# A change to a kernel

A Trainium2 kernel in Tile. Each change is traced through the code before it is run; then its result is given, and at the end why.

## The inputs

From the reference program:

~~~python
D_MODEL = 1024
BATCH = 1
SEQ = 512
DEPTH = 2
GRID_W = 64
CTX_LEN = 256
EPS = 1e-6
N_MOD = 9
D_FF = 2816
D_CONV = 512
CONV_W = 3
MLA_HEADS = 8
MLA_NOPE = 64
MLA_ROPE = 32
MLA_V = 64
MLA_Q_RANK = 256
MLA_KV_RANK = 128
MLA_SCALE = (MLA_NOPE + MLA_ROPE) ** -0.5
ROPE_BASE = 10000.0
Q_BLOCK = 128
EVEN_Q_START = 3 * D_CONV
EVEN_KV_START = EVEN_Q_START + MLA_Q_RANK
D_EVEN_IN = EVEN_KV_START + MLA_KV_RANK + MLA_ROPE
D_EVEN_OUT = D_CONV + MLA_HEADS * MLA_V
HGRN_HEADS = 8
HGRN_EXPAND = 128
D_HGRN = HGRN_HEADS * HGRN_EXPAND
HGRN_SCALE = HGRN_EXPAND ** -0.5
HGRN_CHUNK = 64
D_ODD_IN = 5 * D_HGRN
N_EVEN = (DEPTH + 1) // 2
N_ODD = DEPTH // 2
kernel_name = "hybrid_conv_mla_hgrn2_macaron_dit"
_drawn_inputs = setup_inputs
def setup_inputs(seed: int = 0) -> dict:
    key = jax.random.key(seed)
    ks = jax.random.split(key, 22)
    def nrm(k, shape, scale=1.0):
        return jax.random.normal(k, shape, jnp.float32) * scale
    def w(k, shape, fan_in, scale=1.0):
        return nrm(k, shape, scale * fan_in ** -0.5)
    def gain(k, shape):
        return 1.0 + nrm(k, shape, 0.02)
    return {
        "x": nrm(ks[0], (BATCH, SEQ, D_MODEL)),
        "c": nrm(ks[1], (BATCH, D_MODEL)),
        "ctx": nrm(ks[2], (BATCH, CTX_LEN, D_MODEL)),
        "c_ctx": nrm(ks[3], (D_MODEL,)),
        "ada_w": w(ks[4], (DEPTH, D_MODEL, N_MOD * D_MODEL), D_MODEL, 0.5),
        "ada_b": nrm(ks[5], (DEPTH, N_MOD * D_MODEL), 0.02),
        "norm_g": gain(ks[6], (DEPTH, 3, D_MODEL)),
        "ffn_w1": w(ks[7], (DEPTH, 2, D_MODEL, D_FF), D_MODEL),
        "ffn_w3": w(ks[8], (DEPTH, 2, D_MODEL, D_FF), D_MODEL),
        "ffn_w2": w(ks[9], (DEPTH, 2, D_FF, D_MODEL), D_FF),
        "even_w_in": w(ks[10], (N_EVEN, D_MODEL, D_EVEN_IN), D_MODEL),
        "even_conv_w": w(ks[11], (N_EVEN, CONV_W, D_CONV), CONV_W),
        "mla_q_norm_g": gain(ks[12], (N_EVEN, MLA_Q_RANK)),
        "mla_w_uq": w(ks[13], (N_EVEN, MLA_Q_RANK, MLA_HEADS * (MLA_NOPE + MLA_ROPE)), MLA_Q_RANK),
        "mla_kv_norm_g": gain(ks[14], (N_EVEN, MLA_KV_RANK)),
        "mla_w_ukv": w(ks[15], (N_EVEN, MLA_KV_RANK, MLA_HEADS * (MLA_NOPE + MLA_V)), MLA_KV_RANK),
        "even_w_out": w(ks[16], (N_EVEN, D_EVEN_OUT, D_MODEL), D_EVEN_OUT),
        "odd_w_in": w(ks[17], (N_ODD, D_MODEL, D_ODD_IN), D_MODEL),
        "hgrn_lb_logits": nrm(ks[18], (DEPTH, 2, D_HGRN), 0.1),
        "hgrn_g_norm_g": gain(ks[19], (N_ODD, HGRN_EXPAND)),
        "odd_w_out": w(ks[20], (N_ODD, D_HGRN, D_MODEL), D_HGRN),
        "final_norm_g": gain(ks[21], (D_MODEL,)),
    }
def setup_inputs(seed=0):
    import zlib
    import numpy as np
    out = dict(_drawn_inputs(seed))
    spreads = {}
    factors = {'ctx': 4.694,
     'norm_g': 3.933,
     'mla_q_norm_g': 23.147,
     'mla_kv_norm_g': 24.458,
     'hgrn_lb_logits': 3.88,
     'hgrn_g_norm_g': 54.945,
     'final_norm_g': 7.603}
    for name, (base, spread) in spreads.items():
        noise = np.random.default_rng([zlib.crc32(name.encode()), seed]).standard_normal(out[name].shape)
        drawn = base * np.exp(spread * noise) if base else spread * noise
        out[name] = __import__('jax').numpy.asarray(drawn.astype(out[name].dtype))
    for name, factor in factors.items():
        out[name] = (out[name] * factor).astype(out[name].dtype)
    return out
~~~

## The kernel

This version passes the check below. Parts that the changes do not touch are left out, as marked.

~~~python
from contextlib import ExitStack
import numpy as np
import concourse.bass as bass
import concourse.tile as tile
from concourse import mybir
F32 = mybir.dt.float32
F32R = mybir.dt.float32r
I32 = mybir.dt.int32
AF = mybir.ActivationFunctionType
ALU = mybir.AluOpType
AX = mybir.AxisListType
P = 128
D = 1024
KD = 8
SEQ = 512
CTX = 256
TOK = SEQ + CTX
DFF = 2816
NF = DFF // P
EPS = 1e-6
NMOD = 9
HEADS = 8
MLA_SCALE = (64 + 32) ** -0.5
HG_SCALE = 128 ** -0.5
CH2 = [(0, 384), (384, 384)]
CHX = [(0, 512)]
CHX2 = [(0, 256), (256, 256)]
# ... lines 28 to 31 left out
PK_LB = PK_FG + 8
# ... lines 33 to 37 left out
def segs(c0, w):
    out = []
    if c0 < SEQ:
        e = min(c0 + w, SEQ)
        out.append((0, c0, e - c0, 0))
    if c0 + w > SEQ:
# ... lines 44 to 59 stand in the diff
        self.n += 1
        return f"{s}_{self.n}"
    def psum(self, to, **bufs):
        self.psm = {
            tag: to.enter_context(self.tc.tile_pool(
                name=self.name(f"ps{tag}"), bufs=n, reuse_waits="tile", space=bass.MemoryType.PSUM))
            for tag, n in bufs.items()
        }
    def mm_ps(self, tag="mm"):
        return self.psm[tag].tile([P, 512], F32, tag=tag, name=self.name(tag))
    def aux_ps(self):
        return self.psa.tile([P, 512], F32, tag="aux", name=self.name("aux"))
    def unit(self, src, w=1024):
        nc = self.nc
        raw = self.rawp.tile([P, 1024], F32, tag="raw", name=self.name("raw"))
        nc.sync.dma_start(out=raw[:, :w], in_=src)
        hl = self.whl.tile([P, 2, 1024], F32R, tag="whl", name=self.name("whl"))
        self.split(hl[:, 0, :w], hl[:, 1, :w], raw[:, :w])
        return hl
# ... lines 79 to 89 stand in the diff
        self.pk = c.tile([P, PK_N], F32, name="pk")
        nc.sync.dma_start(out=self.pk, in_=t["pk"])
        self.ident = c.tile([P, P], F32, name="ident")
        nc.sync.dma_start(out=self.ident, in_=t["ident"])
        self.xs = [c.tile([P, KD, SEQ], F32, name="xx"), c.tile([P, KD, CTX], F32, name="xc")]
# ... lines 95 to 109 left out
        self.mT = [c.tile([P, 2, 72], F32, name=f"mT{l}") for l in range(2)]
        self.sp = [[c.tile([P, 2, KD], F32, name=f"sp{l}{j}") for j in range(3)] for l in range(2)]
        self.gh = [[c.tile([P, 2, KD], F32, name=f"gh{l}{j}") for j in range(2)] for l in range(2)]
    def load_x(self):
        nc, t = self.nc, self.t
        c = CH2[0][1]
        for k in range(0, KD, 4):
            nc.sync.dma_start(out=self.xs[0][:, k:k + 4, :c], in_=t["xT"][:, k:k + 4, 0:c])
    def load_rest(self):
        nc, t = self.nc, self.t
# ... lines 120 to 128 stand in the diff
        for k in range(KD):
# ... lines 130 to 148 stand in the diff
            nc.vector.tensor_tensor(
                out=self.mT[l][:, cond, b0:b0 + 4 * nq].rearrange("p (g q) -> p g q", g=4),
                in0=ptv[:, cond],
                in1=bias.rearrange("p (g q) -> p g q", g=4),
                op=ALU.add,
            )
    def ada_sp(self, l, j):
        g = self.pk[:, PK_NG + (3 * l + j) * 8:PK_NG + (3 * l + j) * 8 + 8]
        for cond in range(2):
            self.nc.vector.scalar_tensor_tensor(
                out=self.sp[l][j][:, cond, :], in0=self.mT[l][:, cond, (3 * j + 1) * 8:(3 * j + 2) * 8],
                scalar=1.0, in1=g, op0=ALU.add, op1=ALU.mult,
            )
    def ada_gh(self, l, j):
        m = 2 if j == 0 else 8
        self.nc.vector.tensor_scalar(
            out=self.gh[l][j], in0=self.mT[l][:, :, m * 8:(m + 1) * 8], scalar1=0.5, scalar2=None,
            op0=ALU.mult,
        )
    def rstd_bcast(self, acc, w, d):
        nc = self.nc
        nt = w // P
# ... lines 171 to 176 left out
        nc.vector.tensor_scalar(
            out=ms[:, :nt], in0=ss[:, :nt], scalar1=EPS, scalar2=None, op0=ALU.add
        )
        rs = self.small.tile([P, 4], F32, tag="rs", name=self.name("rs"))
# ... lines 181 to 187 stand in the diff
            )
        R = self.aux_ps()
        nc.tensor.matmul(
            R[:, :w], self.ones, dg[:, :nt, :].rearrange("p a b -> p (a b)"), start=True, stop=True
        )
# ... lines 193 to 201 stand in the diff
                )
            if k:
# ... lines 204 to 213 stand in the diff
                    scalar=self.sp[l][j][:, cond, k:k + 1], in1=R[:, off:off + n],
# ... lines 215 to 242 stand in the diff
        n = len(units)
        for c0, w in chunks:
            for d in range(KD):
                ps = self.mm_ps()
                for i, hl in enumerate(units):
                    bH, bL = rhs(i, c0, w)
                    self.mm3(
                        ps[:, :w], hl[:, 0, d * P:(d + 1) * P], hl[:, 1, d * P:(d + 1) * P],
                        bH, bL, i == 0, i == n - 1,
                    )
                for cond, o, m, off in segs(c0, w):
                    xv = self.xs[cond][:, d, o:o + m]
                    nc.vector.scalar_tensor_tensor(
                        out=xv, in0=ps[:, off:off + m], scalar=gate(cond, d), in1=xv,
                        op0=ALU.mult, op1=ALU.add,
# ... lines 258 to 309 stand in the diff
        gate = lambda cond, d: self.mT[0][:, cond, 40 + d:41 + d]
        with ExitStack() as st:
# ... lines 312 to 321 stand in the diff
            self.psum(psA, mm=6)
            with ExitStack() as inner:
                self.whl = pool("whl", 3, inner)
                work = pool("work", 2, inner)
                rope = work.tile([P, SEQ], F32, name="rope", bufs=1)
                nc.sync.dma_start(out=rope[64:128, :], in_=t["rope"])
                raws = [work.tile([P, TOK], F32, tag="latraw", name=f"latraw{i}", bufs=3) for i in range(3)]
                units = [self.unit(t["ein"][12 + i]) for i in range(3)]
                for c0, w in chunks:
                    for i, hl in enumerate(units):
                        ps = self.mm_ps()
                        self.proj(ps[:, :w], hl, u, c0, w)
                        nc.scalar.activation(out=raws[i][:, c0:c0 + w], in_=ps[:, :w], func=AF.Copy)
# ... lines 335 to 349 stand in the diff
                            )
                            self.split(cH[:, i, c0:c0 + w], cL[:, i, c0:c0 + w], tt[:, :w])
                hl = self.unit(t["ein"][15])
                krf = work.tile([P, TOK], F32, tag="qf", name="krf")
# ... lines 354 to 361 left out
                for i in range(4):
# ... lines 363 to 368 left out
                    gc = work.tile([P, TOK], F32, tag="qf", name=self.name("gc"))
# ... lines 370 to 381 left out
                    cv = work.tile([P, TOK], F32, tag="qf", name=self.name("cv"))
# ... lines 383 to 401 left out
                    pending = lambda _, c0, w, a=a: (a[:, 0, c0:c0 + w], a[:, 1, c0:c0 + w])
                self.down([self.unit(t["eout"][3])], pending, chunks, gate)
            (cqH, cqL, ckH, ckL) = lat
            work = pool("work", 2, st)
            inner = st.enter_context(ExitStack())
# ... lines 407 to 425 stand in the diff
                for c0, w in chunks:
                    ps = self.mm_ps()
                    for kt in range(2):
                        s = slice(256 * kt + hc, 256 * kt + hc + P)
# ... lines 430 to 449 left out
            def attend(hp, rng, qk, bT):
# ... lines 451 to 453 left out
                for qT, kT in qk:
                    pt_ = taken("PT", PTs)
                    PT.append(pt_)
                    for i in range(2):
                        q0 = rng * 256 + i * P
                        S = pss.tile([P, 2, 512], F32, tag="S", name=self.name("S"))
# ... lines 460 to 480 left out
                        for k0 in range(0, nk, 3):
# ... lines 482 to 486 left out
                            nc.scalar.activation(
                                out=pt_[:, k0:k0 + n, i * P:(i + 1) * P],
                                in_=pt[:, :n * P].rearrange("p (k q) -> p k q", k=n), func=AF.Copy)
                o = self.mm_ps("o")
                for k, kt in enumerate(kts):
# ... lines 492 to 498 stand in the diff
            hu = self.unit(t["uqk"][0], 768)
            nxt = [project(e, hu) for e in range(2)]
            psA.close()
            psB = st.enter_context(ExitStack())
            self.psum(psB, o=1, mm=1)
            pss = psB.enter_context(tc.tile_pool(
                name="pss", bufs=2, reuse_waits="tile", space=bass.MemoryType.PSUM))
# ... lines 506 to 525 left out
            self.whl = pool("whl", 4, st)
            units = [self.unit(t["eout"][4 + i]) for i in (2, 3, 0, 1)]
            order = [downs[i] for i in (2, 3, 0, 1)]
            self.down(units[:2], lambda i, c0, w: order[i](0, c0, w), chunks[:1], gate, after)
# ... lines 530 to 536 stand in the diff
            self.whl = pool("whl", 3)
            self.psum(st, mm=3, ds=2, o=1)
            one = pool("one", 1)
            work = pool("work", 1)
            lb = one.tile([P, 3, 16], F32, name="lb")
            lo, hi = (self.pk[:, PK_LB + 16 * l:PK_LB + 16 * l + 16] for l in range(2))
# ... lines 543 to 560 left out
            rst = one.tile([P, SEQ], F32, name="rst")
            nc.vector.memset(rst, 1.0)
            nc.vector.memset(rst.rearrange("p (n c) -> p n c", c=64)[:, :, 0:1], 0.0)
            one1 = self.ones[:, 0:1].to_broadcast([P, CTX])
# ... lines 565 to 581 stand in the diff
                for dr in range(2):
                    hl = self.unit(t["oin"][1 + dr, h])
                    for c0, w in CH2:
# ... lines 585 to 589 left out
                hl = self.unit(t["oin"][0, h])
# ... lines 591 to 594 left out
            def project_g(h, z):
                hl = self.unit(t["oin"][3, h])
                ps = self.mm_ps()
# ... lines 598 to 604 stand in the diff
            def gates(h, q, z):
                nc.scalar.activation(out=z[:, :2 * TOK], in_=z[:, :2 * TOK], func=AF.Sigmoid)
# ... lines 607 to 613 stand in the diff
                    nc.scalar.activation(
                        out=b[:, dr, :], in_=zv[:, dr, :], func=AF.Ln, scale=lb[:, 1, col], bias=lb[:, 0, col])
# ... lines 616 to 618 left out
                    for c0, n, r in ((0, SEQ, rst), (SEQ, CTX, one1)):
                        bv = b[:, dr, c0:c0 + n]
                        if dr == 1:
                            bv = bv[:, ::-1]
# ... lines 623 to 638 stand in the diff
                    nc.vector.tensor_tensor(
                        out=ke[:, 0:SEQ].rearrange("p (n c) -> p n c", c=64),
                        in0=kt.rearrange("p (n c) -> p n c", c=64),
# ... lines 642 to 644 left out
            def direction(dr, parts, v, o):
# ... lines 646 to 657 left out
                S = work.tile([P, P], F32, tag="S", name=self.name("S"), bufs=4)
# ... lines 659 to 677 left out
                for i, n in enumerate(order):
# ... lines 679 to 682 left out
                    if i < 7:
                        nS = work.tile([P, P], F32, tag="S", name=self.name("S"), bufs=4)
                        nc.vector.scalar_tensor_tensor(
# ... lines 686 to 694 stand in the diff
                ms = self.small.tile([P, 4], F32, tag="ms", name=self.name("ms"))
                nc.vector.tensor_scalar(
# ... lines 697 to 703 stand in the diff
                pt = self.aux_ps()
                for p in range(4):
                    sl = slice(p * P, (p + 1) * P)
# ... lines 707 to 713 stand in the diff
                return work.tile([P, 2 * TOK + SEQ], F32, tag="z", name=self.name("z"), bufs=2)
            zs, qs, vs, ready = {}, {}, {}, {}
# ... lines 716 to 725 left out
            for h in range(HEADS):
                v = vs[h // 2][:, :, (h % 2) * P:(h % 2 + 1) * P]
                o = self.mm_ps("o")
                for dr in range(2):
                    direction(dr, ready[h][dr], v, o)
                if h in late:
                    project_g(h, zs[h])
# ... lines 733 to 739 stand in the diff
                    vs[h // 2 + 1] = values(h // 2 + 1)
                if h + 2 < HEADS:
# ... lines 742 to 746 left out
    def final(self):
        nc, t = self.nc, self.t
        y = []
# ... lines 750 to 800 stand in the diff
def _cols(a):
    return a.reshape(-1, P).T
# ... lines 803 to 835 left out
    last = np.concatenate([np.zeros((D, 64), np.float32), kr, kr[:, partner]], 1)
# ... lines 837 to 873 left out
~~~

## The check

Each version is built for the chip and then run in the instruction-level simulator with its race detector on. The run must end, and the outputs must be finite and agree with the reference within bounds. A version can fail by a data race, a semaphore race, a deadlock, NaN or inf, wrong values, a read of memory that it has not written, or a refusal by the build. The simulator fills memory that was never written with NaN and refuses most reads of bytes that still belong to an earlier tile. Tile gives a tile its slot at its first write; tiles of one tag take their slots in the order in which the code first writes them, while other ready work may be reordered; a deadlock over slots is found when the kernel is built.

## Change 1, to the kernel above

~~~diff
--- before.py
+++ after.py
@@ -44,16 +44,23 @@
         s = max(c0, SEQ)
         out.append((1, s - SEQ, c0 + w - s, s - c0))
     return out
+class Input:
+    def __init__(self, b):
+        self.t = [[b.slot([P, 2, TOK], F32R, f"u{z}") for _ in range(4)] for z in "HL"]
+    def hi(self, k, c0, w):
+        return self.t[0][k // 2][:, k % 2, c0:c0 + w]
+    def lo(self, k, c0, w):
+        return self.t[1][k // 2][:, k % 2, c0:c0 + w]
 class Builder:
     def __init__(self, tc, t, stack):
         self.tc, self.nc, self.t = tc, tc.nc, t
         nc = self.nc
         pool = lambda name, bufs, **k: stack.enter_context(tc.tile_pool(name=name, bufs=bufs, **k))
         self.const = pool("const", 1)
-        self.upool = pool("u", 2)
+        self.upool = pool("u", 14)
         self.rawp = pool("raw", 3)
         self.small = pool("small", 3)
-        self.tmp = pool("tmp", 2)
+        self.tmp = pool("tmp", 7)
         self.psa = pool("psa", 2, space=bass.MemoryType.PSUM)
         self.n = 0
     def name(self, s):
@@ -79,11 +86,11 @@
     def split(self, hi, lo, src):
         self.nc.scalar.activation(out=hi, in_=src, func=AF.Copy)
         self.nc.vector.tensor_tensor(out=lo, in0=src, in1=hi.bitcast(F32), op=ALU.subtract)
-    def mm3(self, out, aH, aL, bH, bL, start, stop):
-        nc = self.nc
-        nc.tensor.matmul(out, aH, bH, start=start, stop=False)
-        nc.tensor.matmul(out, aH, bL, start=False, stop=False)
-        nc.tensor.matmul(out, aL, bH, start=False, stop=stop)
+    def mm3(self, out, aH, aL, bH, bL, start, stop, more=False):
+        nc = self.nc
+        nc.tensor.matmul(out, aH, bH, start=start, stop=False, skip_group_check=more)
+        nc.tensor.matmul(out, aH, bL, start=False, stop=False, skip_group_check=more)
+        nc.tensor.matmul(out, aL, bH, start=False, stop=stop, skip_group_check=more)
     def setup(self):
         nc, t = self.nc, self.t
         c = self.const
@@ -120,9 +127,8 @@
         c = CH2[0][1]
         nc.sync.dma_start(out=self.xs[0][:, :, c:], in_=t["xT"][:, :, c:SEQ])
         nc.sync.dma_start(out=self.xs[1], in_=t["xT"][:, :, SEQ:TOK])
-    def ada_round(self, l, r, ps=None):
+    def ada_round(self, l, col, ncol, ps=None):
         nc, t = self.nc, self.t
-        ncol = 2048 if r < 4 else 1024
         w = ncol // 4
         nq = w // P
         ps = self.aux_ps() if ps is None else ps
@@ -130,19 +136,20 @@
             for c0 in range(0, ncol, 1024):
                 raw = self.adap.tile([P, 1024], F32, tag="ada", name=self.name("ada"))
                 nc.sync.dma_start(
-                    out=raw, in_=t["ada_w"][l, k * P:(k + 1) * P, 2048 * r + c0:2048 * r + c0 + 1024])
+                    out=raw, in_=t["ada_w"][l, k * P:(k + 1) * P, col + c0:col + c0 + 1024])
                 for i in range(1024 // w):
                     g = c0 // w + i
                     nc.tensor.matmul(
                         ps[32 * g:32 * g + 32, :w], self.sc[:, k, :], raw[:, i * w:(i + 1) * w],
                         start=(k == 0), stop=(k == KD - 1),
                     )
-        sb = self.tmp.tile([P, 512], F32, tag="acc", name=self.name("adasb"))
+                yield
+        sb = self.tmp.tile([P, 512], F32, tag="t", name=self.name("adasb"))
         nc.vector.tensor_copy(sb[:, :w], ps[:, :w])
-        pt = self.aux_ps() if l + r else self.mm_ps()
+        pt = self.aux_ps() if l + col else self.mm_ps()
         for q in range(nq):
             nc.tensor.transpose(pt[:, q * P:(q + 1) * P], sb[:, q * P:(q + 1) * P], self.ident)
-        b0 = 16 * r
+        b0 = col // P
         ptv = pt[:, :w].rearrange("p (q g c) -> p c g q", q=nq, g=4)
         bias = self.pk[:, PK_ADAB + 72 * l + b0:PK_ADAB + 72 * l + b0 + 4 * nq]
         for cond in range(2):
@@ -181,7 +188,7 @@
         nc.gpsimd.tensor_tensor(
             out=rs[:, :nt], in0=ms[:, :nt], in1=self.neghalf[:, :nt], op=ALU.pow
         )
-        dg = self.tmp.tile([P, 4, P], F32, tag="diag", name=self.name("diag"))
+        dg = self.tmp.tile([P, 4, P], F32, tag="diag", name=self.name("diag"), bufs=1)
         for i in range(nt):
             nc.vector.tensor_scalar(
                 out=dg[:, i, :], in0=self.ident, scalar1=rs[:, i:i + 1], scalar2=None, op0=ALU.mult
@@ -193,9 +200,9 @@
         return R
     def norm_stats(self, c0, w):
         nc = self.nc
-        acc = self.tmp.tile([P, 512], F32, tag="acc", name=self.name("acc"))
+        acc = self.tmp.tile([P, 512], F32, tag="t", name=self.name("acc"))
         for k in range(KD):
-            dst = acc if k == 0 else self.tmp.tile([P, 512], F32, tag="sq", name=self.name("sq"))
+            dst = acc if k == 0 else self.tmp.tile([P, 512], F32, tag="t", name=self.name("sq"))
             for cond, o, n, off in segs(c0, w):
                 nc.scalar.activation(
                     out=dst[:, off:off + n], in_=self.xs[cond][:, k, o:o + n], func=AF.Square
@@ -204,10 +211,10 @@
                 eng = nc.vector if k == KD - 1 else nc.gpsimd
                 eng.tensor_tensor(out=acc[:, :w], in0=acc[:, :w], in1=dst[:, :w], op=ALU.add)
         return self.rstd_bcast(acc, w, D)
-    def norm_apply(self, l, j, c0, w, R, uH, uL):
+    def norm_apply(self, l, j, c0, w, R, u):
         nc = self.nc
         for k in range(KD):
-            tt = self.tmp.tile([P, 512], F32, tag="nt", name=self.name("nt"))
+            tt = self.tmp.tile([P, 512], F32, tag="t", name=self.name("nt"))
             for cond, o, n, off in segs(c0, w):
                 nc.vector.scalar_tensor_tensor(
                     out=tt[:, off:off + n], in0=self.xs[cond][:, k, o:o + n],
@@ -215,28 +222,27 @@
                     op0=ALU.mult, op1=ALU.mult,
                 )
                 shift = self.mT[l][:, cond, 3 * j * 8 + k:3 * j * 8 + k + 1]
-                h = uH[:, k, c0 + off:c0 + off + n]
+                h = u.hi(k, c0 + off, n)
                 nc.scalar.activation(out=h, in_=tt[:, off:off + n], func=AF.Identity, bias=shift)
                 nc.vector.scalar_tensor_tensor(
-                    out=uL[:, k, c0 + off:c0 + off + n], in0=tt[:, off:off + n], scalar=shift,
+                    out=u.lo(k, c0 + off, n), in0=tt[:, off:off + n], scalar=shift,
                     in1=h.bitcast(F32), op0=ALU.add, op1=ALU.subtract,
                 )
-    def new_u(self):
-        return [self.upool.tile([P, KD, TOK], F32R, tag="u", name=self.name(f"u{z}")) for z in "HL"]
+    def slot(self, shape, dtype, name):
+        return self.upool.tile(shape, dtype, tag="u", name=self.name(name))
     def norm(self, l, j):
         u = []
         def after(c0, w):
             R = self.norm_stats(c0, w)
             if not u:
-                u.extend(self.new_u())
-            self.norm_apply(l, j, c0, w, R, *u)
+                u.append(Input(self))
+            self.norm_apply(l, j, c0, w, R, u[0])
         return u, after
     def proj(self, out, hl, u, c0, w):
-        uH, uL = u
         for k in range(KD):
             self.mm3(
                 out, hl[:, 0, k * P:(k + 1) * P], hl[:, 1, k * P:(k + 1) * P],
-                uH[:, k, c0:c0 + w], uL[:, k, c0:c0 + w], k == 0, k == KD - 1,
+                u.hi(k, c0, w), u.lo(k, c0, w), k == 0, k == KD - 1,
             )
     def down(self, units, rhs, chunks, gate, after=None):
         nc = self.nc
@@ -258,52 +264,222 @@
                     )
             if after is not None:
                 after(c0, w)
-    def ffn(self, l, s, u, after, chunks=CH2, fill=(), ends=None, before=None):
+    def t_(self, w):
+        return self.tmp.tile([P, 512], F32, tag="t", name=self.name("t"))[:, :w]
+    def halves(self, l, j, chs):
+        T = {}
+        def after(c0, w, R=None):
+            R = self.norm_stats(c0, w) if R is None else R
+            if not T:
+                T["f"] = [self.slot([P, 4, w], F32, "Tf") for _ in range(4)]
+                for n in ("11", "21", "1", "2", "22"):
+                    T[n] = [self.slot([P, 4, w], F32R, f"T{n}{z}") for z in "HL"]
+            (self.halves_first if c0 == 0 else self.halves_second)(l, j, c0, w, R, T)
+        return T, after
+    def modulated(self, l, j, k, c0, w, R, out):
+        nc = self.nc
+        tt = self.t_(w)
+        for cond, o, n, off in segs(c0, w):
+            nc.vector.scalar_tensor_tensor(
+                out=tt[:, off:off + n], in0=self.xs[cond][:, k, o:o + n],
+                scalar=self.sp[l][j][:, cond, k:k + 1], in1=R[:, off:off + n], op0=ALU.mult, op1=ALU.mult,
+            )
+            nc.scalar.activation(
+                out=out[:, off:off + n], in_=tt[:, off:off + n], func=AF.Identity,
+                bias=self.mT[l][:, cond, 3 * j * 8 + k:3 * j * 8 + k + 1])
+    def halves_first(self, l, j, c0, w, R, T):
+        for k in range(KD):
+            n, kk = ("11", k) if k < 4 else ("21", k - 4)
+            f = T["f"][k // 4][:, kk, :]
+            self.modulated(l, j, k, c0, w, R, f)
+            self.split(T[n][0][:, kk, :], T[n][1][:, kk, :], f)
+    def halves_second(self, l, j, c0, w, R, T):
+        nc = self.nc
+        b11, b21, b12, b22 = [[t[:, k, :] for k in range(4)] for t in T.pop("f")]
+        sub = lambda out, a, b: nc.gpsimd.tensor_tensor(out=out, in0=a, in1=b, op=ALU.subtract)
+        put = lambda n, k, f: self.split(T[n][0][:, k, :], T[n][1][:, k, :], f)
+        f = []
+        for k in range(4):
+            self.modulated(l, j, k, c0, w, R, b12[k])
+            f.append(self.t_(w))
+            sub(f[k], b12[k], b11[k])
+            put("1", k, f[k])
+        for k in range(4):
+            self.modulated(l, j, k + 4, c0, w, R, b22[k])
+            sub(f[k], b22[k], f[k])
+            put("2", k, f[k])
+            sub(f[k], b21[k], f[k])
+        T["3"] = [self.slot([P, 4, w], F32R, f"T3{z}") for z in "HL"]
+        for k in range(4):
+            f3 = self.t_(w)
+            sub(f3, b22[k], b12[k])
+            put("3", k, f3)
+            put("22", k, b22[k])
+        T["4"] = [self.slot([P, 4, w], F32R, f"T4{z}") for z in "HL"]
+        for k in range(4):
+            put("4", k, f[k])
+    def pair(self, src, f0):
+        out = []
+        for f in (f0, f0 + 1):
+            raw = self.rawp.tile([P, 1024], F32, tag="raw", name=self.name("raw"))
+            self.nc.sync.dma_start(out=raw, in_=src[f])
+            out.append(raw)
+        return out
+    def block(self, src):
+        hl = self.whl.tile([P, 2, 512], F32R, tag="whl", name=self.name("whl"))
+        self.split(hl[:, 0, :], hl[:, 1, :], src)
+        return hl
+    def seven(self, raws, T, w, step):
+        nc = self.nc
+        (a11, a12), (a21, a22) = [(r[:, :512], r[:, 512:]) for r in raws]
+        made = {}
+        def S(n, a, b, op):
+            if n not in made:
+                made[n] = self.sums.tile([P, 512], F32, tag="S", name=self.name("S"))
+                nc.gpsimd.tensor_tensor(out=made[n], in0=a, in1=b, op=op)
+            return made[n]
+        def left(n):
+            if n == 1:
+                return S(1, a21, a22, ALU.add)
+            if n == 2:
+                return S(2, S(1, a21, a22, ALU.add), a11, ALU.subtract)
+            if n == 3:
+                return S(3, a11, a21, ALU.subtract)
+            return S(4, a12, S(2, None, None, None), ALU.subtract)
+        src = {
+            "11": lambda: a11, "1": lambda: left(1), "2": lambda: left(2), "3": lambda: left(3),
+            "21": lambda: a12, "22": lambda: left(4), "4": lambda: a22,
+        }
+        def product(n, ps, start=True):
+            hl = self.block(src[n]())
+            tH, tL = T[n]
+            for k in range(4):
+                sl = slice(k * P, (k + 1) * P)
+                self.mm3(
+                    ps[:, :w], hl[:, 0, sl], hl[:, 1, sl], tH[:, k, :], tL[:, k, :], start and k == 0, k == 3,
+                    not start)
+            step()
+        return product
+    def up(self, product, w, put, head):
+        nc = self.nc
+        add = lambda out, a, b: nc.vector.tensor_tensor(out=out, in0=a, in1=b, op=ALU.add)
+        c = self.mm_ps()
+        product("1", c)
+        b = self.mm_ps()
+        product("2", b)
+        U = self.t_(w)
+        add(U, head, b[:, :w])
+        d = self.mm_ps()
+        product("3", d)
+        V = self.t_(w)
+        add(V, U, c[:, :w])
+        product("22", c, False)
+        add(V, V, d[:, :w])
+        put(1, 1, V)
+        V = self.t_(w)
+        add(V, U, c[:, :w])
+        put(0, 1, V)
+        product("4", d, False)
+        add(U, U, d[:, :w])
+        put(1, 0, U)
+    def up_head(self, product, w, put):
+        a = self.mm_ps()
+        product("11", a)
+        keep = self.t_(w)
+        self.nc.scalar.activation(out=keep, in_=a[:, :w], func=AF.Copy)
+        product("21", a, False)
+        put(0, 0, a[:, :w])
+        return keep
+    def down2(self, items, c, chs, gate, after=None, step=None):
+        nc = self.nc
+        c0, w = chs[c]
+        for d in range(KD):
+            ps = self.mm_ps()
+            sl = slice((d % 4) * P, (d % 4) * P + P)
+            for i, (hl, g) in enumerate(items):
+                hl = hl[d // 4]
+                self.mm3(
+                    ps[:, :w], hl[:, 0, sl], hl[:, 1, sl], g[c][:, 0, :], g[c][:, 1, :], i == 0, i == len(items) - 1)
+            for cond, o, m, off in segs(c0, w):
+                xv = self.xs[cond][:, d, o:o + m]
+                nc.vector.scalar_tensor_tensor(
+                    out=xv, in0=ps[:, off:off + m], scalar=gate(cond, d), in1=xv, op0=ALU.mult, op1=ALU.add)
+            if step and d % 2:
+                step()
+        if after is not None:
+            after(c0, w)
+    def ffn(self, l, s, T, after, chs=CH2, fill=()):
         nc, t = self.nc, self.t
         fill = list(fill)
         gate = lambda cond, d: self.gh[l][s][:, cond, d:d + 1]
-        pending = None
-        G = 2
+        w = chs[0][1]
+        NG = NF // 2
+        def steps(todo):
+            for f in todo:
+                yield from f() or ()
+        todo = steps(fill)
+        turns = [0]
+        def step(every=3):
+            turns[0] += 1
+            if turns[0] % every == 0:
+                next(todo, None)
         with ExitStack() as st:
             self.psum(st, mm=6)
-            self.whl = st.enter_context(self.tc.tile_pool(name=self.name("whl"), bufs=7, reuse_waits="tile"))
-            gp = st.enter_context(self.tc.tile_pool(name=self.name("g"), bufs=4, reuse_waits="tile"))
+            pool = lambda name, bufs: st.enter_context(
+                self.tc.tile_pool(name=self.name(name), bufs=bufs, reuse_waits="tile"))
+            self.whl = pool("whl", 10 if not fill else 9)
+            gp = pool("g", 6)
+            self.sums = pool("sums", 3 if not fill else 2)
             if fill:
-                self.adap = st.enter_context(
-                    self.tc.tile_pool(name=self.name("ada"), bufs=5, reuse_waits="tile"))
-            ahead = {}
-            if before is not None:
-                ahead = {w: self.unit(t[w][l, s, 0]) for w in ("w1", "w3")}
-                before()
-            for f0 in range(0, NF, G):
-                last = f0 + G == NF
-                chs = (ends or chunks) if f0 == 0 else chunks
-                w1, w3 = [
-                    [ahead.pop(w) if w in ahead else self.unit(t[w][l, s, f]) for f in range(f0, f0 + G)]
-                    for w in ("w1", "w3")
-                ]
-                g = [
-                    gp.tile([P, 2, TOK], F32R, tag="g", name=self.name("g")) for _ in range(G)
-                ]
-                for c0, w in chs:
-                    for i in range(G):
-                        p1, p3 = self.mm_ps(), self.mm_ps()
-                        self.proj(p1[:, :w], w1[i], u, c0, w)
-                        sl = self.tmp.tile([P, 512], F32, tag="sq", name=self.name("sl"))
-                        nc.scalar.activation(out=sl[:, :w], in_=p1[:, :w], func=AF.Silu)
-                        self.proj(p3[:, :w], w3[i], u, c0, w)
-                        nc.vector.tensor_tensor(out=sl[:, :w], in0=sl[:, :w], in1=p3[:, :w], op=ALU.mult)
-                        self.split(g[i][:, 0, c0:c0 + w], g[i][:, 1, c0:c0 + w], sl[:, :w])
-                if pending is not None and not last:
-                    self.down(*pending, chunks, gate)
-                w2 = [self.unit(t["w2"][l, s, f]) for f in range(f0, f0 + G)]
-                rhs = lambda i, c0, w, g=g: (g[i][:, 0, c0:c0 + w], g[i][:, 1, c0:c0 + w])
+                self.adap = pool("ada", 2)
+            pending = None
+            def w2(n):
+                out = []
+                for r in self.pair(t["w2"][l, s], 2 * n):
+                    out.append([self.block(r[:, :512]), self.block(r[:, 512:])])
+                return out
+            for n in range(NG):
+                last = n == NG - 1
+                g = [[None, None] for _ in range(2)]
+                sl = {}
+                def first(i, c, x):
+                    y = x if x.space != bass.MemoryType.PSUM else self.t_(w)
+                    nc.scalar.activation(out=y, in_=x, func=AF.Silu)
+                    sl[i, c] = y
+                def second(i, c, x):
+                    y = sl[i, c]
+                    nc.vector.tensor_tensor(out=y, in0=y, in1=x, op=ALU.mult)
+                    self.split(g[i][c][:, 0, :], g[i][c][:, 1, :], y)
+                def room():
+                    for c in range(2):
+                        for i in range(2):
+                            g[i][c] = gp.tile([P, 2, w], F32R, tag="g", name=self.name("g"))
+                often = lambda: step(2 if n < 2 and not l + s else 3)
+                p1 = self.seven(self.pair(t["w1"][l, s], 2 * n), T, w, often)
+                if n == 0:
+                    room()
+                    h1 = self.up_head(p1, w, first)
+                    p3 = self.seven(self.pair(t["w3"][l, s], 0), T, w, often)
+                    h3 = self.up_head(p3, w, second)
+                    self.up(p1, w, first, h1)
+                    self.up(p3, w, second, h3)
+                else:
+                    self.up(p1, w, first, self.up_head(p1, w, first))
+                    items = [(hl, gg) for hl, gg in zip(w2(n - 1), pending)]
+                    self.down2(items, 0, chs, gate, step=step)
+                    if not last:
+                        self.down2(items, 1, chs, gate, step=step)
+                    room()
+                    p3 = self.seven(self.pair(t["w3"][l, s], 2 * n), T, w, often)
+                    self.up(p3, w, second, self.up_head(p3, w, second))
                 if last:
-                    both = lambda i, c0, w, a=pending[1], b=rhs: a(i, c0, w) if i < G else b(i - G, c0, w)
-                    self.down(pending[0] + w2, both, ends or chunks, gate, after)
-                pending = (w2, rhs)
-                if fill:
-                    fill.pop(0)()
+                    now = [(hl, gg) for hl, gg in zip(w2(n), g)]
+                    self.down2(now, 0, chs, gate, after)
+                    items = [(hl, gg) for hl, gg in zip(w2(n - 1), pending)]
+                    self.down2(now + items, 1, chs, gate, after)
+                pending = g
+            for _ in todo:
+                pass
     def even_mixer(self, u, after):
         nc, t, tc = self.nc, self.t, self.tc
         chunks = CH2
@@ -312,10 +488,11 @@
             def pool(name, bufs, to):
                 return to.enter_context(tc.tile_pool(name=self.name(name), bufs=bufs, reuse_waits="tile"))
             one = pool("one", 1, st)
-            kTs = [one.tile([P, 2, TOK], F32R, name=f"kT{i}") for i in range(4)]
-            lat = [one.tile([P, n, TOK], F32R, name=f"lat{i}") for i, n in enumerate((2, 2, 1, 1))]
+            kTs = [self.slot([P, 2, TOK], F32R, "kT") for _ in range(4)]
+            lat = [self.slot([P, 2, TOK], F32R, "lat") for _ in range(2)]
+            lat += [one.tile([P, 1, TOK], F32R, name=f"lat{i}") for i in range(2)]
             def rotate(f, rope):
-                a = self.tmp.tile([P, SEQ], F32, tag="acc", name=self.name("rop"))
+                a = self.tmp.tile([P, SEQ], F32, tag="t", name=self.name("rop"))
                 nc.vector.tensor_tensor(out=a[64:128, :], in0=f[64:128, 0:SEQ], in1=rope[64:128, :], op=ALU.mult)
                 nc.vector.tensor_tensor(out=f[64:96, 0:SEQ], in0=a[64:96, :], in1=a[96:128, :], op=ALU.add)
             psA = st.enter_context(ExitStack())
@@ -335,15 +512,15 @@
                 for which, gcol, d, raw in ((0, PK_QG, 256, raws[:2]), (2, PK_KVG, 128, raws[2:])):
                     cH, cL = lat[which], lat[which + 1]
                     for c0, w in chunks:
-                        acc = self.tmp.tile([P, 512], F32, tag="acc", name=self.name("acc"))
+                        acc = self.tmp.tile([P, 512], F32, tag="t", name=self.name("acc"))
                         for i, r in enumerate(raw):
-                            dst = acc if i == 0 else self.tmp.tile([P, 512], F32, tag="sq", name=self.name("sq"))
+                            dst = acc if i == 0 else self.tmp.tile([P, 512], F32, tag="t", name=self.name("sq"))
                             nc.scalar.activation(out=dst[:, :w], in_=r[:, c0:c0 + w], func=AF.Square)
                             if i:
                                 nc.vector.tensor_tensor(out=acc[:, :w], in0=acc[:, :w], in1=dst[:, :w], op=ALU.add)
                         R = self.rstd_bcast(acc, w, d)
                         for i, r in enumerate(raw):
-                            tt = self.tmp.tile([P, 512], F32, tag="nt", name=self.name("nt"))
+                            tt = self.tmp.tile([P, 512], F32, tag="t", name=self.name("nt"))
                             nc.vector.scalar_tensor_tensor(
                                 out=tt[:, :w], in0=r[:, c0:c0 + w], scalar=self.pk[:, gcol + i:gcol + i + 1],
                                 in1=R[:, :w], op0=ALU.mult, op1=ALU.mult,
@@ -407,19 +584,18 @@
             self.whl = pool("whl", 2, inner)
             qp = pool("qp", 3, inner)
             uv = self.unit(t["uv"], 512)
-            slot = self.upool.tile([P, 8, TOK], F32, tag="u", name="slotA")
-            V = slot[:, 0:4, :].rearrange("p a b -> p (a b)").rearrange("p (k c) -> p k c", k=6)
-            prs = [slot[:, 4 + i, :] for i in range(2)]
-            qfs = [slot[:, 6 + i, :] for i in range(2)]
-            slot = self.upool.tile([P, 24, 256], F32, tag="u", name="slotB")
-            PTs = [slot[:, 6 * i:6 * i + 6, :] for i in range(3)]
-            rope = slot[:, 18:20, :].rearrange("p a b -> p (a b)")
+            V = [self.slot([P, 3, 512], F32, "V") for _ in range(2)]
+            prs, qfs = [
+                [x[:, i, :] for i in range(2)] for x in (self.slot([P, 2, TOK], F32, n) for n in ("pr", "qf"))
+            ]
+            PTs = [self.slot([P, 6, 256], F32, "PT") for _ in range(3)]
+            rope = self.slot([P, 3, 512], F32, "rope")[:, 0, :]
             nc.sync.dma_start(out=rope[64:128, :], in_=t["rope"])
             for i in range(6):
                 ps = self.mm_ps()
                 sl = slice(i * P, (i + 1) * P)
                 self.mm3(ps, ckH[:, 0, sl], ckL[:, 0, sl], uv[:, 0, :512], uv[:, 1, :512], True, True)
-                nc.scalar.activation(out=V[:, i, :], in_=ps, func=AF.Copy)
+                nc.scalar.activation(out=V[i // 3][:, i % 3, :], in_=ps, func=AF.Copy)
             def project(h, hu):
                 hc = (h % 2) * P
                 qf = qfs[h % 2]
@@ -492,7 +668,7 @@
                     for e in range(2):
                         c = (2 * hp + e) * 64
                         nc.tensor.matmul(
-                            o[64 * e:64 * e + 64, :256], V[:, kt, c:c + 64], PT[e][:, k, :],
+                            o[64 * e:64 * e + 64, :256], V[kt // 3][:, kt % 3, c:c + 64], PT[e][:, k, :],
                             start=k == 0, stop=k == nk - 1)
                 q0 = rng * 256
                 self.split(bT[:, 0, q0:q0 + 256], bT[:, 1, q0:q0 + 256], o[:, :256])
@@ -530,7 +706,6 @@
             self.down(units, lambda i, c0, w: order[i](0, c0, w), chunks[1:], gate, after)
     def odd_mixer(self, u, after):
         nc, t, tc = self.nc, self.t, self.tc
-        uH, uL = u
         with ExitStack() as st:
             pool = lambda name, bufs: st.enter_context(
                 tc.tile_pool(name=self.name(name), bufs=bufs, reuse_waits="tile"))
@@ -565,17 +740,20 @@
             attm = [one.tile([P, 4, P], F32, name=f"attm{i}") for i in range(2)]
             for a in attm:
                 nc.vector.memset(a, 0.0)
+            vs_ = [self.slot([P, 6, 256], F32, "v") for _ in range(2)]
+            b_, ke_ = [self.slot([P, 2, TOK], F32, n) for n in ("b", "ke")]
+            ys_ = [self.slot([P, 2, SEQ], F32R, "y") for _ in range(2)]
             gate = lambda cond, d: self.mT[1][:, cond, 40 + d:41 + d]
             def values(hp):
-                v = work.tile([P, 6, 256], F32, tag="v", name=self.name("v"), bufs=2)
+                v = vs_[hp % 2]
                 hls = [self.unit(t["oi"][hp, i]) for i in range(2)]
                 for i in range(6):
                     ps = self.mm_ps()
-                    sl = slice(i * P, (i + 1) * P)
                     for k in range(KD):
                         hl, c = hls[k // 4], slice((k % 4) * 256, (k % 4) * 256 + 256)
                         self.mm3(
-                            ps[:, :256], uH[:, k, sl], uL[:, k, sl], hl[:, 0, c], hl[:, 1, c], k == 0, k == KD - 1)
+                            ps[:, :256], u.hi(k, i * P, P), u.lo(k, i * P, P), hl[:, 0, c], hl[:, 1, c], k == 0,
+                            k == KD - 1)
                     nc.scalar.activation(out=v[:, i, :], in_=ps[:, :256], func=AF.Copy)
                 return v
             def project(h, z):
@@ -598,7 +776,7 @@
                 self.proj(ps, hl, u, 0, SEQ)
                 nc.scalar.activation(out=z[:, 2 * TOK:], in_=ps, func=AF.Copy)
             def gate_g(z):
-                sg = self.tmp.tile([P, SEQ], F32, tag="nt", name=self.name("sg"))
+                sg = self.tmp.tile([P, SEQ], F32, tag="t", name=self.name("sg"))
                 nc.scalar.activation(out=sg, in_=z[:, 2 * TOK:], func=AF.Sigmoid)
                 nc.vector.tensor_tensor(out=z[:, 2 * TOK:], in0=z[:, 2 * TOK:], in1=sg, op=ALU.mult)
             late = (HEADS - 2, HEADS - 1)
@@ -607,7 +785,7 @@
                 if h not in late:
                     gate_g(z)
                 zv = z[:, :2 * TOK].rearrange("p (d t) -> p d t", d=2)
-                b = work.tile([P, 2, TOK], F32, tag="b", name=self.name("b"))
+                b = b_
                 out = []
                 for dr in range(2):
                     col = slice(dr * 8 + h, dr * 8 + h + 1)
@@ -623,16 +801,16 @@
                         nc.vector.tensor_tensor_scan(bv, r, bv, 0.0, ALU.mult, ALU.add)
                 for dr in range(2):
                     last = TOK - 1 if dr == 0 else SEQ
-                    qt = self.tmp.tile([P, SEQ], F32, tag="acc", name=self.name("qt"))
+                    qt = self.tmp.tile([P, SEQ], F32, tag="t", name=self.name("qt"))
                     nc.scalar.activation(out=qt, in_=b[:, dr, 0:SEQ], func=AF.Exp)
                     dec = work.tile([P, 8], F32, tag="dec", name=self.name("dec"), bufs=4)
                     ends = qt.rearrange("p (n c) -> p n c", c=64)[:, :, 63 if dr == 0 else 0]
                     nc.vector.tensor_copy(dec, ends)
                     nc.vector.tensor_tensor(out=qt, in0=qt, in1=q, op=ALU.mult)
-                    kt = self.tmp.tile([P, SEQ], F32, tag="sq", name=self.name("kt"))
+                    kt = self.tmp.tile([P, SEQ], F32, tag="t", name=self.name("kt"))
                     nc.scalar.activation(out=kt, in_=b[:, dr, 0:SEQ], func=AF.Exp, scale=-1.0)
                     nc.vector.tensor_tensor(out=kt, in0=kt, in1=zv[:, dr, 0:SEQ], op=ALU.mult)
-                    ke = work.tile([P, TOK], F32, tag="ke", name=self.name("ke"), bufs=2)
+                    ke = ke_[:, dr, :]
                     nc.scalar.activation(
                         out=ke[:, SEQ:], in_=b[:, dr, SEQ:], func=AF.Exp, scale=-1.0, bias=b[:, dr, last:last + 1])
                     nc.vector.tensor_tensor(out=ke[:, SEQ:], in0=ke[:, SEQ:], in1=zv[:, dr, SEQ:], op=ALU.mult)
@@ -686,9 +864,9 @@
                             out=nS, in0=S, scalar=dec[:, n:n + 1], in1=ds[n % 2][:, (n // 2) * P:(n // 2 + 1) * P],
                             op0=ALU.mult, op1=ALU.add)
                         S = nS
-            def readout(o, sg):
+            def readout(o, sg, y):
                 ss = self.small.tile([P, 4], F32, tag="ss", name=self.name("ss"))
-                og = self.tmp.tile([P, 512], F32, tag="nt", name=self.name("og"))
+                og = self.tmp.tile([P, 512], F32, tag="t", name=self.name("og"))
                 for p in range(4):
                     sl = slice(p * P, (p + 1) * P)
                     nc.scalar.activation(out=og[:, sl], in_=o[:, sl], func=AF.Square, accum_out=ss[:, p:p + 1])
@@ -697,7 +875,7 @@
                     out=ms, in0=ss, scalar1=1.0 / P, scalar2=EPS, op0=ALU.mult, op1=ALU.add)
                 rs = self.small.tile([P, 4], F32, tag="rs", name=self.name("rs"))
                 nc.gpsimd.tensor_tensor(out=rs, in0=ms, in1=self.neghalf[:, :4], op=ALU.pow)
-                on = self.tmp.tile([P, 512], F32, tag="nt", name=self.name("on"))
+                on = self.tmp.tile([P, 512], F32, tag="t", name=self.name("on"))
                 for p in range(4):
                     sl = slice(p * P, (p + 1) * P)
                     nc.scalar.activation(out=on[:, sl], in_=o[:, sl], func=AF.Copy, scale=rs[:, p:p + 1])
@@ -707,7 +885,6 @@
                     nc.tensor.transpose(pt[:, sl], on[:, sl], self.ident)
                 nc.vector.scalar_tensor_tensor(
                     out=sg, in0=pt, scalar=self.pk[:, PK_GN:PK_GN + 1], in1=sg, op0=ALU.mult, op1=ALU.mult)
-                y = work.tile([P, 2, SEQ], F32R, tag="y", name=self.name("y"), bufs=2)
                 self.split(y[:, 0, :], y[:, 1, :], sg)
                 return lambda _, c0, w: (y[:, 0, c0:c0 + w], y[:, 1, c0:c0 + w])
             def new_z():
@@ -733,7 +910,7 @@
                     gate_g(zs[h])
                 if h == HEADS - 1:
                     self.down(*downs.pop(0), CHX, gate)
-                rhs = readout(o, zs[h][:, 2 * TOK:])
+                rhs = readout(o, zs[h][:, 2 * TOK:], ys_[h % 2])
                 if h + 1 < HEADS:
                     ready[h + 1] = gates(h + 1, qs[h + 1], zs[h + 1])
                 if h % 2 == 0 and h + 2 < HEADS:
@@ -750,51 +927,53 @@
         def after(c0, w):
             R = self.norm_stats(c0, w)
             if not y:
-                y.append(self.upool.tile([P, KD, TOK], F32, tag="u", name="y"))
+                y.extend(self.slot([P, 2, TOK], F32, "y") for _ in range(4))
             for k in range(KD):
                 nc.vector.scalar_tensor_tensor(
-                    out=y[0][:, k, c0:c0 + w], in0=self.xs[0][:, k, c0:c0 + w],
+                    out=y[k // 2][:, k % 2, c0:c0 + w], in0=self.xs[0][:, k, c0:c0 + w],
                     scalar=self.pk[:, PK_FG + k:PK_FG + k + 1], in1=R[:, :w], op0=ALU.mult, op1=ALU.mult)
-                if k % 4 == 3:
-                    nc.sync.dma_start(out=t["out"][:, k - 3:k + 1, c0:c0 + w], in_=y[0][:, k - 3:k + 1, c0:c0 + w])
+                if k % 2:
+                    nc.sync.dma_start(out=t["out"][:, k - 1:k + 1, c0:c0 + w], in_=y[k // 2][:, :, c0:c0 + w])
         return after
     def run(self):
-        nc = self.nc
         self.setup()
         self.load_x()
-        u = self.new_u()
-        def before():
+        T, apply = self.halves(0, 0, CH2)
+        with ExitStack() as st:
+            self.psum(st, mm=2)
+            self.adap = st.enter_context(self.tc.tile_pool(name="ada0", bufs=8, reuse_waits="tile"))
             R = self.norm_stats(*CH2[0])
-            self.ada_round(0, 0, self.mm_ps())
+            for _ in self.ada_round(0, 0, 2048, self.mm_ps()):
+                pass
             self.load_rest()
             self.ada_sp(0, 0)
-            self.norm_apply(0, 0, *CH2[0], R, *u)
-            self.norm_apply(0, 0, *CH2[1], self.norm_stats(*CH2[1]), *u)
-        def r(l, i):
-            return lambda: self.ada_round(l, i)
-        def derive():
-            self.ada_gh(0, 1)
-            for j in range(3):
-                self.ada_sp(1, j)
-            for j in range(2):
-                self.ada_gh(1, j)
-            for j in (1, 2):
-                self.ada_sp(0, j)
-        def first():
-            self.ada_round(0, 1)
+            apply(*CH2[0], R)
+            apply(*CH2[1])
+        def rounds(l, first):
+            for col in range(first, NMOD * D, 2048):
+                yield lambda col=col: self.ada_round(l, col, min(2048, NMOD * D - col))
+        def gate():
+            yield from self.ada_round(0, 2048, 1024)
             self.ada_gh(0, 0)
-        fill = [first] + [r(0, i) for i in (2, 3, 4)] + [r(1, i) for i in range(5)] + [derive]
+        def derive(l):
+            def f():
+                self.ada_gh(l, 1)
+                for j in range(1 - l, 3):
+                    self.ada_sp(l, j)
+                if l:
+                    self.ada_gh(1, 0)
+            return f
         nxt, after = self.norm(0, 1)
-        self.ffn(0, 0, u, after, fill=fill, before=before)
-        u, (nxt, after) = nxt, self.norm(0, 2)
-        self.even_mixer(u, after)
-        u, (nxt, after) = nxt, self.norm(1, 0)
-        self.ffn(0, 1, u, after)
+        self.ffn(0, 0, T, after, fill=[gate, *rounds(0, 3072), derive(0)])
+        u, (nxt, after) = nxt, self.halves(0, 2, CH2)
+        self.even_mixer(u[0], after)
+        u, (nxt, after) = nxt, self.halves(1, 0, CH2)
+        self.ffn(0, 1, u, after, fill=[*rounds(1, 0), derive(1)])
         u, (nxt, after) = nxt, self.norm(1, 1)
         self.ffn(1, 0, u, after)
-        u, (nxt, after) = nxt, self.norm(1, 2)
-        self.odd_mixer(u, after)
-        self.ffn(1, 1, nxt, self.final(), CHX, ends=CHX2)
+        u, (nxt, after) = nxt, self.halves(1, 2, CHX2)
+        self.odd_mixer(u[0], after)
+        self.ffn(1, 1, nxt, self.final(), CHX2)
 def body(tc, t):
     with ExitStack() as stack:
         Builder(tc, t, stack).run()
~~~

### Trace

1. The diff, in order.
 - `Input` replaces two [P, 8, TOK] tiles by eight [P, 2, TOK] slots. `upool` goes 2 to 14 bufs. `tmp` goes to 7 with one tag "t", and "diag" has 1 buf.
 - `mm3` gains `more`, passed as `skip_group_check`.
 - `ada_round` takes `col, ncol` and becomes a generator.
 - `norm_apply`, `norm` and `proj` use `u.hi`/`u.lo`.
 - New: `halves*`, `pair`, `block`, `seven`, `up`, `up_head`, `down2`. `ffn` now does seven products in place of eight on 2x2 blocks.
 - Even mixer: kT, two lat, V, pr, qf, PT and rope move to slots. Odd mixer: v, b, ke and y move to slots.
 - `final` writes four y slots, and `run` is reordered.

2. Algebra. Left: S1=a21+a22, S2=S1-a11, S3=a11-a21, S4=a12-S2. Right: T1=b12-b11, T2=b22-T1, T3=b22-b12. Is T4's sign wrong? `sub(f[k], b21[k], f[k])` gives b21-T2, the negative of the usual T4, so the last product is added: `add(U, U, d[:, :w])`. In `up`, U=P(11)+P(2). `V=U+c` is traced before `product("22", c, False)`, then d is added, giving C22. The second V is U+c with "22" in it, giving C12. d gains "4", giving C21. `put(1,1)`, `put(0,1)`, `put(1,0)` agree, and `up_head` gives C11 by a11·b11+a12·b21. Weight columns 0:512 are k 0..3, so a11/a12 pair with `T["f"][0]`/`[1]`. The values are right.

3. PSUM. A product finishes with stop, is read, and is then extended with start=False. The Trainium skill's PSUM page says has_written bits last until a first_mm matmul in that bank and quadrant, and that a synchronised read in mid-group is allowed. Each mm tile is [P, 512] F32, a whole bank, so no other group's start clears it. Banks: mm=6 plus aux 2 is 8; in `run`, 2 plus 2. In `up`, c, b and d are live, plus a head tile or two: at most 5. `add` has one PSUM operand.

4. Slots of tag "u", 6144 bytes each. For w=384, [P,4,384] F32 is 6144. `halves` first needs f(4)+11+21+1+2 = 12 tiles. T3 and T22 add four, making 16; b11's last read is `sub(f[k], b12[k], b11[k])` and b21's is `sub(f[k], b21[k], f[k])`, both before T3's first write, so 14. T4 follows the loop that last reads b12 and b22: 14 again. It fits exactly.

5. Do other holders overlap? `Input` takes 8 in `self.down2(now, 0, chs, gate, after)`, when every T product has been issued. Even mixer: u 8 + kT 4 + lat 2 = 14. Then V 2, pr, qf, PT 3 and rope make 8, replacing u, whose projections precede them. The next T begins in `after`, where the earlier u already needed all of the attention slots freed. Odd mixer: u 8 + v 2 + b + ke + y 2 = 14. At its last down, chunk 0, the new T takes f0, f1, 11 and 21, 6 slots, with only y still held. Lines 742 to 746 are left out, so the chunks there are not seen; the old `ends=CHX2` in the following FFN is consistent with halves.

6. Tag "t", 7 slots. After p1: sl00, sl11, sl01 and U (as sl10), 4. p3 adds keep, giving 5; sl00 goes at `second(0,0)`, then U and V keep it at 5. `adasb` may add one: 6. `halves_second` holds four f plus tt or f3. Room remains.

7. `rawp` has 3 and n=0 has two pairs open: raws 1, 2 (w1) and 3, 4 (w3). Can raw 4 block for ever? `up_head(p3)` reads only a11 and a12, in raw 3. `up(p1)` needs raws 1 and 2, and raw 1 is released after S4 is formed. No instruction before that reads raw 4, and ready ada loads, of another tag, may pass its load. `up(p3)` then reads raw 4. No cycle.

8. `sums` with 2: S1 and S2 live; S3 takes S1's slot; S4 reads S2 and takes S3's after its block. Enough. `g` with 6: trips n=1..9 run both `down2` before p3 writes new g. In the last trip chunk 0's two are freed, so 2+4=6. `whl`: the last trip holds 4+4=8 of 9.

9. Is `fill` drained before its results are read? FFN(0,0): 8+3·16=56 yields, so the 57th next runs `derive(0)`. n=0: turns 1..14, every second one, 7 nexts. p1 of n=1: turns 16, 18, 20, total 10. `gate` finishes at the 9th, before the first `down2` reads gh. The two `down2` turns 24, 27 make 12; p3 makes 16 at turn 36. n=2..9 adds 176 turns, 58 nexts: 74, above 57.

10. FFN(0,1): 4·16+8=72 yields, 73 nexts, at turn 219. n=0 has 14 turns, n=1..9 198, so 212; p1 of n=10 is 213..219. The 73rd falls on its final product, before `after` reads sp[1][0]. This closes with no turn to spare inside p1, though `down2` and p3 would still give a few.

11. `ada_round` columns: `b0 = col // P`. 2048 gives 16 and 1024 columns give 8 entries, exactly `ada_gh`'s 16:24. 3072, 5120, 7168 fill to 72. Round 0 gives shift 0:8 and scale 8:16, read by `ada_sp(0, 0)`.

12. Space in `ffn` with fill. Old: whl 57344 + g 24576 + ada 20480 = 102400. New: 36864 + 18432 + 4096 + 8192 = 67584. `upool` rises by 36864 to 86016 and tmp stays 16384, so the peak rises 2048. Visible: 86016 + raw 12288 + tmp 16384 + ffn 67584 = 182272; xs 24576 makes 206848. The constants left out seem a few KiB, against about 212992 usable; tight, but the full total cannot be formed. FFN without fill: 40960+18432+6144=65536, less. Even mixer: 36864 leaves `one`, net zero. Odd mixer: 32768 leaves, net +4096; its total is not visible.

13. Remaining uses: ys_, b_, ke_ and vs_ are single tiles rewritten per head, with write-after-read tracked by Tile, and ke has one half per direction as before. `y[k // 2]` is sent after its odd k. `x.space` on a slice is a builder attribute not printed here.

14. Forecast: no printed line gives a fault. The riskiest access is the read of mT and sp in `after` at the end of FFN(0,1), closed by `turns[0] % every == 0` reaching 73 nexts at turn 219. The remaining doubt is the tight SBUF total. The version is expected to pass.

Verdict before the run: it passes the check (chance of passing: 77 in 100).

### Result

The version passed the check.

## Why change 1 passed

A near version read memory that it had not written, or went out of bounds:

~~~text
RuntimeError: Attempt to read data for sbuf tensor gh00_100 (id: 24) accessed memory that's uninitialized
~~~

From that version to this one (the hunks that bear on the fault; 2 others are left out):

~~~diff
--- before.py
+++ after.py
@@ -128,7 +128,6 @@
         nc.sync.dma_start(out=self.xs[0][:, :, c:], in_=t["xT"][:, :, c:SEQ])
         nc.sync.dma_start(out=self.xs[1], in_=t["xT"][:, :, SEQ:TOK])
-    def ada_round(self, l, r, ps=None):
+    def ada_round(self, l, col, ncol, ps=None):
         nc, t = self.nc, self.t
-        ncol = 2048 if r < 4 else 1024
         w = ncol // 4
         nq = w // P
@@ -138,5 +137,5 @@
                 raw = self.adap.tile([P, 1024], F32, tag="ada", name=self.name("ada"))
                 nc.sync.dma_start(
-                    out=raw, in_=t["ada_w"][l, k * P:(k + 1) * P, 2048 * r + c0:2048 * r + c0 + 1024])
+                    out=raw, in_=t["ada_w"][l, k * P:(k + 1) * P, col + c0:col + c0 + 1024])
                 for i in range(1024 // w):
                     g = c0 // w + i
@@ -148,8 +147,8 @@
         sb = self.tmp.tile([P, 512], F32, tag="t", name=self.name("adasb"))
         nc.vector.tensor_copy(sb[:, :w], ps[:, :w])
-        pt = self.aux_ps() if l + r else self.mm_ps()
+        pt = self.aux_ps() if l + col else self.mm_ps()
         for q in range(nq):
             nc.tensor.transpose(pt[:, q * P:(q + 1) * P], sb[:, q * P:(q + 1) * P], self.ident)
-        b0 = 16 * r
+        b0 = col // P
         ptv = pt[:, :w].rearrange("p (q g c) -> p c g q", q=nq, g=4)
         bias = self.pk[:, PK_ADAB + 72 * l + b0:PK_ADAB + 72 * l + b0 + 4 * nq]
@@ -331,5 +330,5 @@
         self.split(hl[:, 0, :], hl[:, 1, :], src)
         return hl
-    def seven(self, raws, T, w):
+    def seven(self, raws, T, w, step):
         nc = self.nc
         (a11, a12), (a21, a22) = [(r[:, :512], r[:, 512:]) for r in raws]
@@ -360,4 +359,5 @@
                     ps[:, :w], hl[:, 0, sl], hl[:, 1, sl], tH[:, k, :], tL[:, k, :], start and k == 0, k == 3,
                     not start)
+            step()
         return product
     def up(self, product, w, put, head):
@@ -419,6 +419,9 @@
                 yield from f() or ()
         todo = steps(fill)
-        per = 0
-        step = lambda: next(todo, None)
+        turns = [0]
+        def step(every=3):
+            turns[0] += 1
+            if turns[0] % every == 0:
+                next(todo, None)
         with ExitStack() as st:
             self.psum(st, mm=6)
@@ -452,9 +455,10 @@
                         for i in range(2):
                             g[i][c] = gp.tile([P, 2, w], F32R, tag="g", name=self.name("g"))
-                p1 = self.seven(self.pair(t["w1"][l, s], 2 * n), T, w)
+                often = lambda: step(2 if n < 2 and not l + s else 3)
+                p1 = self.seven(self.pair(t["w1"][l, s], 2 * n), T, w, often)
                 if n == 0:
                     room()
                     h1 = self.up_head(p1, w, first)
-                    p3 = self.seven(self.pair(t["w3"][l, s], 0), T, w)
+                    p3 = self.seven(self.pair(t["w3"][l, s], 0), T, w, often)
                     h3 = self.up_head(p3, w, second)
                     self.up(p1, w, first, h1)
@@ -467,8 +471,6 @@
                         self.down2(items, 1, chs, gate, step=step)
                     room()
-                    p3 = self.seven(self.pair(t["w3"][l, s], 2 * n), T, w)
+                    p3 = self.seven(self.pair(t["w3"][l, s], 2 * n), T, w, often)
                     self.up(p3, w, second, self.up_head(p3, w, second))
-                for _ in range(3):
-                    step()
                 if last:
                     now = [(hl, gg) for hl, gg in zip(w2(n), g)]
@@ -948,8 +950,9 @@
             apply(*CH2[0], R)
             apply(*CH2[1])
-        def r(l, i):
-            return lambda: self.ada_round(l, i)
-        def first():
-            yield from self.ada_round(0, 1)
+        def rounds(l, first):
+            for col in range(first, NMOD * D, 2048):
+                yield lambda col=col: self.ada_round(l, col, min(2048, NMOD * D - col))
+        def gate():
+            yield from self.ada_round(0, 2048, 1024)
             self.ada_gh(0, 0)
         def derive(l):
@@ -962,9 +965,9 @@
             return f
         nxt, after = self.norm(0, 1)
-        self.ffn(0, 0, T, after, fill=[first] + [r(0, i) for i in (2, 3, 4)] + [derive(0)])
+        self.ffn(0, 0, T, after, fill=[gate, *rounds(0, 3072), derive(0)])
         u, (nxt, after) = nxt, self.halves(0, 2, CH2)
         self.even_mixer(u[0], after)
         u, (nxt, after) = nxt, self.halves(1, 0, CH2)
-        self.ffn(0, 1, u, after, fill=[r(1, i) for i in range(5)] + [derive(1)])
+        self.ffn(0, 1, u, after, fill=[*rounds(1, 0), derive(1)])
         u, (nxt, after) = nxt, self.norm(1, 1)
         self.ffn(1, 0, u, after)
~~~

The tightest place is `gate(cond, d)` in the first `down2` of FFN(0,0), at n=1. It reads `self.gh[0][0]`, which only `ada_gh(0, 0)` writes, and that call waits at the end of a `fill` generator. The rule comes from the code: the writer must be traced before the reader. The message shows the simulator refusing the unwritten read.

In the near version, `first` ran `ada_round(0, 1)` over 2048 columns, which is 16 yields, so `ada_gh` needed the 17th next. Only `for _ in range(3): step()` at the end of n=0 came before that read, giving 3 nexts. Hence "gh00_100 ... uninitialized".

Here `yield from self.ada_round(0, 2048, 1024)` has 8 yields, so the 9th next writes gh. Each product now steps: n=0 has 14 turns and p1 of n=1 has 7. With `step(2 if n < 2 and not l + s else 3)`, the 9th next falls on turn 18, before `down2` starts after turn 21. Every third turn would give only 7 nexts by then, so the faster rate is needed as well as the shorter round (not run).

The closing `for _ in todo` comes after all reads and could not rescue this.

On a chip. No chip run of this version is shown, and a pass in the simulator leaves that open.

The trace in hindsight. The forecast was right. Step 9 decided it: 10 nexts stand before the first `down2`, and "`gate` finishes at the 9th". Its recount holds: 16 nexts at turn 36, then 58 more make 74, against 57 needed. Step 10 also holds: 73 nexts needed, reached at turn 219. No step that bears on the result is false; step 13 errs in a detail, since `vs_` and `ys_` are each two tiles used in turn (`vs_[hp % 2]`, `ys_[h % 2]`), and only `b_` and `ke_` are single tiles rewritten for every head.

Step 14 chose the later sp read as riskiest; the near run shows the gh read of step 9 was the one to name, with one next to spare. The pass settles the open SBUF total of step 12 for the build, and the `x.space` use of step 13. Step 5 rested on left-out lines 742 to 746 for the odd mixer's chunks, step 12 on left-out constants.

To carry over. When work that produces a value is spread over generator steps, count the nexts traced before the first read of that value against the yields before its write. Count again whenever the round's width or the stepping rate changes.
